# A change to a kernel

A Trainium2 kernel in Tile. Each change is traced through the code before it is run; then its result is given, and at the end why.

## The inputs

From the reference program:

~~~python
D_MODEL = 2048
BATCH = 1
SEQ = 256
DEPTH = 1
DEC_BATCH = 8
DEC_SEQ = 4
PAST_LEN = 2048
PAGE_SIZE = 128
D_MIX = 2 * D_MODEL
D_SSD = D_MIX // 2
SSD_HEAD_DIM = 64
SSD_HEADS = D_SSD // SSD_HEAD_DIM
SSD_GROUPS = 4
SSD_STATE = 128
SSD_CHUNK = 128
CONV_W = 4
CONV_DIM = D_SSD + 2 * SSD_GROUPS * SSD_STATE
D_CM = D_MIX - D_SSD
CM_GROUPS = 16
CM_GROUP_DIM = D_CM // CM_GROUPS
CM_CHUNK = 128
D_FF = -(-(8 * D_MODEL) // (3 * 256)) * 256
D_PLE = 256
D_IN = 2 * D_SSD + 2 * SSD_GROUPS * SSD_STATE + SSD_HEADS + 2 * D_CM
EPS = 1e-6
kernel_name = "hybrid_ssd_chunkmlp_decoder_step"
_first_inputs = setup_inputs
~~~

The reference program's inputs, by name, type and shape:

~~~text
x_prompt: float32 [1, 256, 2048]
x_sample: float32 [8, 4, 2048]
state_ssm: float32 [1, 8, 32, 64, 128]
state_conv: float32 [1, 8, 3, 3072]
p_prompt: float32 [1, 1, 256, 256]
p_sample: float32 [1, 8, 4, 256]
g_mix: float32 [1, 2048]
w_in: float32 [1, 2048, 9248]
conv_w: float32 [1, 4, 3072]
conv_b: float32 [1, 3072]
dt_bias: float32 [1, 32]
a_log: float32 [1, 32]
d_skip: float32 [1, 32]
g_ssd: float32 [1, 2048]
g_cm: float32 [1, 2048]
w_s: float32 [1, 16, 128, 128]
b_s: float32 [1, 16, 128]
w_out: float32 [1, 4096, 2048]
g_ffn: float32 [1, 2048]
w_gate: float32 [1, 2048, 5632]
w_up: float32 [1, 2048, 5632]
w_down: float32 [1, 5632, 2048]
g_pg: float32 [1, 2048]
w_pg: float32 [1, 2048, 2048]
w_ple: float32 [1, 256, 2048]
g_final: float32 [2048]
~~~

## The kernel

This version passes the check below.

~~~python
import math
from contextlib import ExitStack
import numpy as np
import concourse.bass as bass
import concourse.tile as tile
from concourse import mybir
from concourse._compat import with_exitstack
F32 = mybir.dt.float32
F32R = mybir.dt.float32r
I32 = mybir.dt.int32
AF = mybir.ActivationFunctionType
ALU = mybir.AluOpType
PSUM = bass.MemoryType.PSUM
P = 128
NT = 288
KD = 16
EPS = 1e-6
NSLAB = 72
GELU_A = math.sqrt(0.044715)
GELU_B = math.sqrt(2.0 / math.pi)
V_MIX, V_FFN, V_PG, V_FIN, V_SSD, V_CM, V_DSK, V_CB, V_CW = 0, 16, 32, 48, 64, 80, 96, 112, 136
NVEC = 232
C_T1, C_U, C_I, C_I4, C_RM, C_TS, C_US, C_BM = 0, 128, 256, 384, 416, 424, 552, 680
NCST = 936
@with_exitstack
def hybrid_step(ctx: ExitStack, tc: tile.TileContext, xT, wa, wd, wple, pT, vec, cst, wdt, dtal,
                sconv, h0T, wsT, wsS, bsP, bsS,
                o_y, o_ssmp, o_conv, o_ssms, o_v):
    nc = tc.nc
    cp = ctx.enter_context(tc.tile_pool(name="const", bufs=1))
    st = ctx.enter_context(tc.tile_pool(name="stream", bufs=3))
    sp = ctx.enter_context(tc.tile_pool(name="slabs", bufs=NSLAB))
    box = dict(pool=sp, tag="slab", bufs=NSLAB)
    pa = ctx.enter_context(tc.tile_pool(name="pacc", bufs=3, space=PSUM))
    pb = ctx.enter_context(tc.tile_pool(name="pbig", bufs=5, space=PSUM))
    def slab(dt=F32, name="slab"):
        return sp.tile([P, NT], dt, tag="slab", name=name)
    def tmp(name):
        return box["pool"].tile([P, NT], F32, tag=box["tag"], name=name, bufs=box["bufs"])
    def big(name="pb"):
        return pb.tile([P, 512], F32, tag="pb", name=name)
    def small(shape, name, bufs=1, dt=F32):
        return cp.tile(shape, dt, tag=name, name=name, bufs=bufs)
    def r3(ap, b):
        return ap.rearrange("p (a b) -> p a b", b=b)
    def bc_in(ap, n):
        return ap.unsqueeze(2).to_broadcast([ap.shape[0], ap.shape[1], n])
    def bc_mid(ap, n):
        return ap.unsqueeze(1).to_broadcast([ap.shape[0], n, ap.shape[1]])
    def f32(ap):
        return ap.bitcast(F32)
    def rsqrt_compact(ss, n, eps, name):
        x = small([P, 3], name + "x")
        y = small([P, 3], name + "y")
        t = small([P, 3], name + "t")
        nc.vector.tensor_scalar(x, ss, 1.0 / n, eps, op0=ALU.mult, op1=ALU.add)
        nc.vector.tensor_scalar(t.bitcast(I32), x.bitcast(I32), 1, None, op0=ALU.logical_shift_right)
        nc.vector.tensor_scalar(y.bitcast(I32), t.bitcast(I32), -1, 0x5F3759DF, op0=ALU.mult, op1=ALU.add)
        for _ in range(3):
            nc.vector.tensor_mul(t, y, y)
            nc.vector.scalar_tensor_tensor(t, t, -0.5, x, op0=ALU.mult, op1=ALU.mult)
            nc.vector.scalar_tensor_tensor(y, t, 1.5, y, op0=ALU.add, op1=ALU.mult)
        return y
    def rep4(pool, ap, eng=None):
        r = pool.tile([P, P], F32, tag="rep4", name="rep4", bufs=2 if pool is cp else 5)
        (eng or nc.gpsimd).tensor_copy(r3(r, 32), bc_mid(ap, 4))
        return r
    def rstd_compact(acc, n, eps, name):
        accs = acc if isinstance(acc, list) else [acc]
        ps = big()
        for c in range(3):
            for i, a in enumerate(accs):
                lhs = a[:, c * P:(c + 1) * P] if c < 2 else rep4(cp, a[:, 256:288], nc.vector)
                nc.tensor.matmul(ps[:, c:c + 1], lhsT=lhs, rhs=ones[:, 0:1], start=i == 0, stop=i == len(accs) - 1)
        return rsqrt_compact(ps[:, 0:3], n, eps, name)
    def bcast_tokens(r, keep_psum=False):
        ps = big()
        for c in range(2):
            nc.tensor.matmul(ps[:, c * P:(c + 1) * P], lhsT=r[:, c:c + 1].to_broadcast([P, P]),
                             rhs=ident, start=True, stop=True)
        nc.tensor.matmul(ps[:, 256:288], lhsT=r[0:32, 2:3].to_broadcast([32, P]),
                         rhs=ident[0:32, 0:32], start=True, stop=True)
        if keep_psum:
            return ps[:, :NT]
        o = slab(name="rs")
        nc.scalar.copy(o, ps[:, :NT])
        return o
    class SumSq:
        def __init__(self):
            self.acc = None
        def add(self, x, scratch=None):
            s = scratch if scratch is not None else tmp("sq") if self.acc is not None else slab(name="sq")
            nc.scalar.activation(s, x, AF.Square)
            if self.acc is None:
                self.acc = s
            else:
                nc.gpsimd.tensor_add(self.acc, self.acc, s)
    def split(x, gain=None, const=None, make=None):
        make = make or slab
        hi, lo = make(F32R, "hi"), make(F32R, "lo")
        if gain is not None:
            nc.scalar.activation(hi, x, AF.Identity, scale=gain)
            nc.vector.scalar_tensor_tensor(lo, x, gain, f32(hi), op0=ALU.mult, op1=ALU.subtract)
        elif const is not None:
            nc.scalar.activation(hi, x, AF.Copy, scale=const)
            nc.vector.scalar_tensor_tensor(lo, x, const, f32(hi), op0=ALU.mult, op1=ALU.subtract)
        else:
            nc.scalar.copy(hi, x)
            nc.vector.tensor_sub(lo, x, f32(hi))
        return hi, lo
    def load(src, k):
        raw = st.tile([P, 2048], F32, tag="raw", name="raw")
        nc.sync.dma_start(raw[:, :k * P], src.rearrange("p k m -> p (k m)"))
        return raw
    def split_w(raw, k0, n):
        w_hi = st.tile([P, 1024], F32R, tag="whi", name="whi")
        w_lo = st.tile([P, 1024], F32R, tag="wlo", name="wlo")
        a, b = w_hi[:, :n * P], w_lo[:, :n * P]
        r = raw[:, k0 * P:(k0 + n) * P]
        nc.scalar.copy(a, r)
        nc.vector.tensor_sub(b, r, f32(a))
        return w_hi, w_lo
    def mm3(ps, w, k, act, first, last):
        hi, lo = act
        wh, wl = w[0][:, k * P:(k + 1) * P], w[1][:, k * P:(k + 1) * P]
        nc.tensor.matmul(ps, lhsT=wh, rhs=hi, start=first, stop=False)
        nc.tensor.matmul(ps, lhsT=wh, rhs=lo, start=False, stop=False)
        nc.tensor.matmul(ps, lhsT=wl, rhs=hi, start=False, stop=last)
    def mtile(srcs, acts, loaded=None):
        ps = pa.tile([P, NT], F32, tag="acc", name="acc")
        total, at = len(acts), 0
        for src in srcs:
            k = src.shape[1]
            raw = loaded.pop(0) if loaded else load(src, k)
            for k0 in range(0, k, 8) if k > 11 else ((0, 6) if k > 8 else (0,)):
                n = min(8, k - k0) if k > 11 else ((6, k - 6)[k0 > 0] if k > 8 else k)
                w = split_w(raw, k0, n)
                for i in range(n):
                    mm3(ps, w, i, acts[at], at == 0, at == total - 1)
                    at += 1
        return ps
    vecs = small([P, NVEC], "vec")
    csts = small([P, NCST], "cst")
    dtals = small([P, 64], "dtal")
    scv = small([P, 24, 8, 3], "scv")
    cvo = small([P, 24, 9, 3], "cvo")
    ones = small([P, P], "ones")
    T1, U, ident = (csts[:, c:c + P] for c in (C_T1, C_U, C_I))
    I4 = csts[:, C_I4:C_I4 + 32]
    rmask = csts[:, C_RM:C_RM + 8]
    TsR, UsR = csts[0:32, C_TS:C_TS + P], csts[0:32, C_US:C_US + P]
    Ts, Us = TsR[:, 0:32], UsR[:, 0:32]
    bmask = csts[:, C_BM:C_BM + 256]
    def vcol(base, i):
        return vecs[:, base + i:base + i + 1]
    warm = small([P, 1], "warm")
    nc.gpsimd.memset(ones, 1.0)
    nc.scalar.activation(warm, ones[:, 0:1], AF.Exp)
    start = tc.tile_pool(name="start", bufs=1)
    s0 = start.__enter__()
    xin = [s0.tile([P, 4, NT], F32, name=f"xin{q}") for q in range(4)]
    wdts = s0.tile([P, KD, 32], F32, name="wdts")
    gw = s0.tile([P, KD, 32], F32, name="gw")
    cwh = small([P, 120], "cwh")
    wu = big("warm")
    for _ in range(14):
        nc.tensor.matmul(wu[:, 0:P], lhsT=ones, rhs=ones, start=True, stop=True)
    nc.scalar.dma_start(vecs, vec)
    first = []
    for q in range(4):
        nc.sync.dma_start(xin[q], xT[:, 4 * q:4 * q + 4])
        raw = st.tile([P, 2048], F32, tag="raw", name="raw")
        nc.sync.dma_start(raw[:, 0:1024].rearrange("p (m k) -> p m k", m=2),
                          wa[0:2, :, 4 * q:4 * q + 4].rearrange("m p k j -> p m (k j)"))
        first.append(raw)
        if q == 0:
            nc.sync.dma_start(wdts, wdt)
    w2 = load(wa[2], KD)
    nc.sync.dma_start(csts, cst)
    nc.sync.dma_start(dtals, dtal)
    nc.sync.dma_start(scv, sconv)
    xk = [xin[k // 4][:, k % 4] for k in range(KD)]
    n_act = []
    ps01 = [pa.tile([P, NT], F32, tag="acc", name="acc") for _ in range(2)]
    pdt = big("pdt")
    for q in range(4):
        n_act += [split(xk[k], gain=vcol(V_MIX, k)) for k in range(4 * q, 4 * q + 4)]
        w = split_w(first[q], 0, 8)
        for m in range(2):
            for k in range(4):
                mm3(ps01[m], w, 4 * m + k, n_act[4 * q + k], q == 0 and k == 0, q == 3 and k == 3)
        if q == 0:
            nc.vector.tensor_mul(gw, wdts, bc_in(vecs[:, V_MIX:V_MIX + 16], 32))
        for k in range(4):
            nc.tensor.matmul(pdt[32 * k:32 * k + 32, 0:NT], lhsT=gw[:, 4 * q + k], rhs=xk[4 * q + k],
                             start=q == 0, stop=q == 3, tile_position=(0, 32 * k))
    nc.vector.tensor_scalar_mul(cwh, vecs[:, V_CB:V_CB + 120], 0.5)
    def x_sumsq():
        sq = [s0.tile([P, 4, NT], F32, name=f"sq{q}") for q in range(4)]
        for q in range(4):
            nc.scalar.activation(sq[q], xin[q], AF.Square)
            if q % 2:
                nc.vector.tensor_add(sq[q - 1], sq[q - 1], sq[q])
        a = sq[0]
        nc.vector.tensor_add(a, a, sq[2])
        nc.vector.tensor_add(a[:, 0:2], a[:, 0:2], a[:, 2:4])
        nc.vector.tensor_add(a[:, 0], a[:, 0], a[:, 1])
        return a[:, 0]
    dt = small([P, 3, 32], "dt")
    dtA = small([P, 3, 32], "dtA")
    dtAh = small([P, 3, 32], "dtAh", dt=F32R)
    dtAl = small([P, 3, 32], "dtAl", dt=F32R)
    Ur = small([P, P], "Ur", dt=F32R)
    dec = small([P, 3, 32], "dec")
    Etm = small([P, 2, 32], "Etm")
    dec1 = small([P, 32], "dec1")
    decS = small([P, 8, 32], "decS")
    rs_box = {}
    def norm_work():
        rs_box["r"] = rstd_compact(x_sumsq(), 2048.0, EPS, "rm")
    def dt_work():
        df = s0.tile([P, 384], F32, name="dtf")
        nc.scalar.copy(df[:, 0:NT], pdt[:, 0:NT])
        nc.vector.tensor_copy(r3(df[:, NT:384], 32), bc_mid(df[:, 256:288], 3))
        pd = big("pd")
        for c in range(3):
            nc.tensor.matmul(pd[:, 32 * c:32 * c + 32], lhsT=df[:, c * P:(c + 1) * P], rhs=I4, start=True, stop=True)
        x, t, w, s = (small([P, 3, 32], "dtw" + n) for n in "xtws")
        for c in range(3):
            nc.vector.scalar_tensor_tensor(x[:, c], pd[:, 32 * c:32 * c + 32], rs_box["r"][:, c:c + 1],
                                           dtals[:, 0:32], op0=ALU.mult, op1=ALU.add)
        nc.vector.scalar_tensor_tensor(t, x, -1.0, x, op0=ALU.mult, op1=ALU.max)
        nc.scalar.activation(t, t, AF.Exp, scale=-1.0)
        nc.vector.tensor_scalar_add(w, t, 2.0)
        nc.vector.reciprocal(w, w)
        nc.vector.tensor_mul(w, w, t)
        nc.vector.tensor_mul(s, w, w)
        nc.vector.tensor_scalar_mul(t, s, 1.0 / 17.0)
        for j in (15, 13, 11, 9, 7, 5, 3):
            nc.vector.scalar_tensor_tensor(t, t, 1.0 / j, s, op0=ALU.add, op1=ALU.mult)
        nc.vector.scalar_tensor_tensor(t, t, 1.0, w, op0=ALU.add, op1=ALU.mult)
        nc.vector.tensor_scalar_max(x, x, 0.0)
        nc.vector.scalar_tensor_tensor(dt, t, 2.0, x, op0=ALU.mult, op1=ALU.add)
        ea = small([P, 32], "ea")
        nc.scalar.activation(ea, dtals[:, 32:64], AF.Exp)
        nc.vector.scalar_tensor_tensor(dtA, dt, -1.0, bc_mid(ea, 3), op0=ALU.mult, op1=ALU.mult)
        nc.vector.tensor_copy(dtAh, dtA)
        nc.vector.tensor_sub(dtAl, dtA, f32(dtAh))
        nc.scalar.copy(Ur, U)
    def decay_work():
        ps = big("pdec")
        nc.tensor.matmul(ps[:, 0:64], lhsT=U, rhs=dtA[:, 0:2], start=True, stop=True)
        nc.tensor.matmul(ps[:, 64:96], lhsT=UsR, rhs=dtA[0:32, 2], start=True, stop=True)
        nc.tensor.matmul(ps[:, 96:128], lhsT=T1, rhs=dtA[:, 1], start=True, stop=True)
        nc.tensor.matmul(ps[:, 128:160], lhsT=TsR, rhs=dtA[0:32, 2], start=True, stop=True)
        nc.tensor.matmul(ps[:, 160:192], lhsT=ones, rhs=dtA[:, 1], start=True, stop=True)
        nc.scalar.activation(dec.rearrange("p a b -> p (a b)"), ps[:, 0:96], AF.Exp)
        nc.scalar.activation(Etm.rearrange("p a b -> p (a b)"), ps[:, 96:160], AF.Exp)
        nc.scalar.activation(dec1, ps[:, 160:192], AF.Exp)
    def decay_sample():
        ps = big("pdec")
        for b in range(8):
            nc.tensor.matmul(ps[:, 192 + 32 * b:224 + 32 * b], lhsT=rmask[0:32, b:b + 1].to_broadcast([32, P]),
                             rhs=dtA[0:32, 2], start=True, stop=True)
        nc.scalar.activation(decS.rearrange("p a b -> p (a b)"), ps[:, 192:448], AF.Exp)
    sd_box = {}
    ssd_done = set()
    conv = {}
    def conv_tile(i, ps):
        rs = rs_box["rs"]
        cb = st.tile([P, 315], F32, tag="cbuf", name="cbuf", bufs=2)
        pr, sa = cb[:, 0:259], cb[:, 259:315].rearrange("p (b t) -> p b t", t=7)
        nc.gpsimd.memset(pr[:, 0:3], 0.0)
        nc.gpsimd.tensor_copy(sa[:, :, 0:3], scv[:, i])
        nc.vector.tensor_mul(pr[:, 3:259], ps[:, 0:256], rs[:, 0:256])
        nc.vector.tensor_mul(sa[:, :, 3:7], r3(ps[:, 256:288], 4), r3(rs[:, 256:288], 4))
        nc.gpsimd.tensor_copy(cvo[:, i, 0], pr[:, 256:259])
        nc.gpsimd.tensor_copy(cvo[:, i, 1:9], sa[:, :, 4:7])
        a, t = slab(name="cva"), slab(name="cvt")
        asm = r3(a[:, 256:288], 4)
        wt = [cwh[:, 24 + 4 * i + j:25 + 4 * i + j] for j in range(4)]
        nc.scalar.activation(a[:, 0:256], pr[:, 0:256], AF.Identity, scale=wt[0], bias=cwh[:, i:i + 1])
        nc.gpsimd.tensor_scalar(asm, sa[:, :, 0:4], wt[0], cwh[:, i:i + 1], op0=ALU.mult, op1=ALU.add)
        for j in range(1, 4):
            nc.vector.scalar_tensor_tensor(a[:, 0:256], pr[:, j:j + 256], wt[j], a[:, 0:256],
                                           op0=ALU.mult, op1=ALU.add)
            nc.vector.scalar_tensor_tensor(asm, sa[:, :, j:j + 4], wt[j], asm, op0=ALU.mult, op1=ALU.add)
        nc.scalar.activation(t, a, AF.Tanh)
        nc.vector.scalar_tensor_tensor(a, t, 1.0, a, op0=ALU.add, op1=ALU.mult)
        conv[i] = a
    def ssd_group(g):
        sd = sd_box["pool"]
        def T(shape, name, bufs=1, dtp=F32):
            return sd.tile(shape, dtp, tag=name, name=name, bufs=bufs)
        xs = [conv[4 * g + j] for j in range(4)]
        Bf, Cf = conv.pop(16 + g), conv.pop(20 + g)
        hs = slice(8 * g, 8 * g + 8)
        def cols(ap, c):
            return ap[:, c * P:(c + 1) * P]
        def make_R(c, hb):
            rh, rl = T([P, 512], "Rh", 2, F32R), T([P, 512], "Rl", 1, F32R)
            k = 8 * g + 4 * hb
            nc.gpsimd.tensor_mul(r3(rh, P), bc_mid(T1, 4), bc_in(f32(dtAh[:, c, k:k + 4]), P))
            for i in range(4):
                nc.scalar.activation(cols(rl, i), T1, AF.Identity, scale=f32(dtAl[:, c, k + i:k + i + 1]))
            return rh, rl
        def seg(R):
            ps = big()
            nc.tensor.matmul(ps, lhsT=Ur, rhs=R[0], start=True, stop=False)
            nc.tensor.matmul(ps, lhsT=Ur, rhs=R[1], start=False, stop=True)
            M = T([P, 512], "M", 4)
            nc.scalar.activation(M, ps, AF.Exp)
            return M
        def mask(M, c):
            nc.vector.tensor_mul(r3(M, P), r3(M, P), bc_mid(cbm[:, c], 4))
        def x_tm(src, c):
            ps = big()
            for j in range(4):
                nc.tensor.transpose(cols(ps, j), src[j], ident)
            xd = T([P, 512], "xdt", 3)
            nc.vector.tensor_mul(r3(xd, 64), r3(ps, 64), bc_in(dt[:, c, hs], 64))
            xw = T([P, 512], "xw", 2)
            nc.gpsimd.tensor_mul(r3(xw, 64), r3(xd, 64), bc_in(dec[:, c, hs], 64))
            return xd, xw
        def y_chunk(c, xd, M, yoE):
            py = big()
            for j in range(4):
                for e in range(2):
                    h = 2 * j + e
                    nc.tensor.matmul(py[64 * e:64 * e + 64, j * P:(j + 1) * P], lhsT=xd[:, h * 64:h * 64 + 64],
                                     rhs=cols(M[h // 4], h % 4), start=True, stop=yoE is None)
                if yoE is not None:
                    nc.tensor.matmul(cols(py, j), lhsT=cols(yoE, j), rhs=ident, start=False, stop=True)
            for j in range(4):
                o = cols(xs[j], c)
                nc.vector.scalar_tensor_tensor(o, o, vcol(V_DSK, 4 * g + j), cols(py, j), op0=ALU.mult, op1=ALU.add)
        def scaled(ps, e):
            o = T([P, 512], "yoE", 1)
            nc.vector.tensor_mul(r3(o, 64), r3(ps, 64), bc_in(Etm[:, e, hs], 64))
            return o
        def new_states(q):
            for i in range(4):
                b = 4 * q + i
                bm = T([P, P], "bm", 4, F32R)
                nc.scalar.activation(bm, f32(bst), AF.Identity, scale=rmask[:, b:b + 1])
                ps = big()
                nc.tensor.matmul(ps, lhsT=bm, rhs=xst, start=True, stop=True)
                nc.vector.tensor_add(h0[q][:, i], h0[q][:, i], ps)
            nc.gpsimd.dma_start(o_ssms[g, q], h0[q])
        def decay_h0(q):
            for i in range(4):
                hh = h0[q][:, i]
                nc.gpsimd.tensor_mul(r3(hh, 64), r3(hh, 64), bc_in(decS[:, 4 * q + i, hs], 64))
        h0 = []
        for q in range(2):
            t = T([P, 4, 512], "h0", 2)
            nc.gpsimd.dma_start(t, h0T[g, q])
            h0.append(t)
        brep = rep4(sd, Bf[:, 256:288])
        R0 = [make_R(0, hb) for hb in range(2)]
        xrep = [rep4(sd, xs[j][:, 256:288]) for j in range(4)]
        yield
        ps = big()
        for c in range(2):
            nc.tensor.matmul(cols(ps, c), lhsT=cols(Bf, c), rhs=cols(Cf, c), start=True, stop=True)
        nc.tensor.matmul(ps[0:32, 256:288], lhsT=Bf[:, 256:288], rhs=Cf[:, 256:288], start=True, stop=True)
        cbm = T([P, 2, P], "cbm")
        cbs = T([32, 32], "cbs")
        nc.vector.tensor_mul(cbm, r3(ps[:, 0:256], P), bc_mid(T1, 2))
        nc.vector.tensor_mul(cbs, ps[0:32, 256:288], Ts)
        M0 = [seg(r) for r in R0]
        ps = big()
        for c in range(2):
            nc.tensor.transpose(cols(ps, c), cols(Bf, c), ident)
        nc.tensor.transpose(cols(ps, 2), brep, ident)
        btm = T([P, 256], "btm")
        nc.scalar.copy(btm, ps[:, 0:256])
        bst = T([P, P], "bst", dtp=F32R)
        nc.scalar.copy(bst, ps[:, 256:384])
        nc.vector.tensor_sub(bst[64:128], ps[64:128, 256:384], f32(bst[64:128]))
        xd0, xw0 = x_tm([cols(x, 0) for x in xs], 0)
        R1 = [make_R(1, hb) for hb in range(2)]
        for m in M0:
            mask(m, 0)
        yield
        M1 = [seg(r) for r in R1]
        xd1, xw1 = x_tm([cols(x, 1) for x in xs], 1)
        ps = big()
        nc.tensor.matmul(ps, lhsT=cols(btm, 0), rhs=xw0, start=True, stop=True)
        S = T([P, 512], "S")
        nc.scalar.copy(S, ps)
        for m in M1:
            mask(m, 1)
        Rs = T([32, 8, 32], "Rs")
        nc.gpsimd.tensor_mul(Rs, bc_mid(Ts, 8), bc_in(dtA[0:32, 2, hs], 32))
        yield
        y_chunk(0, xd0, M0, None)
        ps = big()
        nc.tensor.matmul(ps, lhsT=cols(Cf, 1), rhs=S, start=True, stop=True)
        yoE = scaled(ps, 0)
        nc.gpsimd.tensor_mul(r3(S, 64), r3(S, 64), bc_in(dec1[:, hs], 64))
        ps = big()
        nc.tensor.matmul(ps, lhsT=cols(btm, 1), rhs=xw1, start=True, stop=True)
        nc.vector.tensor_add(S, S, ps)
        nc.gpsimd.dma_start(o_ssmp[:, 512 * g:512 * g + 512], S)
        ps = big()
        nc.tensor.matmul(ps[0:32, 0:256], lhsT=Us, rhs=Rs.rearrange("p a b -> p (a b)"), start=True, stop=True)
        Msm = T([32, 8, 32], "Msm")
        nc.scalar.activation(Msm.rearrange("p a b -> p (a b)"), ps[0:32, 0:256], AF.Exp)
        xdr, xwr = x_tm(xrep, 2)
        Cb = T([P, 8, 32], "Cb")
        nc.gpsimd.tensor_mul(Cb, bc_mid(Cf[:, 256:288], 8), bmask.rearrange("p (a b) -> p a b", b=32))
        nc.gpsimd.tensor_mul(Msm, Msm, bc_mid(cbs, 8))
        yield
        y_chunk(1, xd1, M1, yoE)
        po = big()
        for b in (0, 2, 4, 6, 1, 3, 5, 7):
            q = 32 * (b // 2)
            nc.tensor.matmul(po[q:q + 32, :], lhsT=Cb[:, b], rhs=h0[b // 4][:, b % 4], start=b % 2 == 0,
                             stop=b % 2 == 1, tile_position=(0, q))
        yoS = scaled(po, 1)
        xst = T([P, 512], "xst", dtp=F32R)
        nc.scalar.copy(xst, xwr)
        for q in (32, 96):
            nc.gpsimd.tensor_sub(xst[q:q + 32], xwr[q:q + 32], f32(xst[q:q + 32]))
        decay_h0(0)
        yield
        py = big()
        for j in range(4):
            for e in range(2):
                h = 2 * j + e
                nc.tensor.matmul(py[64 * e:64 * e + 64, j * 32:j * 32 + 32], lhsT=xdr[0:32, h * 64:h * 64 + 64],
                                 rhs=Msm[:, h], start=True, stop=False, tile_position=(0, 64 * e))
            nc.tensor.matmul(py[:, j * 32:j * 32 + 32], lhsT=cols(yoS, j), rhs=I4, start=False, stop=True)
        for j in range(4):
            o = xs[j][:, 256:288]
            nc.vector.scalar_tensor_tensor(o, o, vcol(V_DSK, 4 * g + j), py[:, j * 32:j * 32 + 32],
                                           op0=ALU.mult, op1=ALU.add)
        new_states(0)
        decay_h0(1)
        yield
        new_states(1)
        ssd_done.add(g)
    ycat = [None] * 32
    def z_tile(i, ps, grp):
        zr, t = slab(name="zr"), slab(name="zt")
        nc.vector.tensor_mul(zr, ps, rs_box["rs"])
        nc.scalar.activation(t, zr, AF.Tanh, scale=0.5)
        nc.vector.scalar_tensor_tensor(zr, t, 1.0, zr, op0=ALU.add, op1=ALU.mult)
        y = conv[i]
        nc.gpsimd.tensor_mul(y, y, zr)
        grp.add(y, scratch=t)
    def y_norm_a(g, grp):
        return g, rstd_compact(grp.acc, 512.0, 4.0 * EPS, "rg")
    def y_norm_b(g, r):
        rb = bcast_tokens(r)
        for j in range(4):
            i = 4 * g + j
            y = conv.pop(i)
            nc.vector.tensor_mul(y, y, rb)
            ycat[i] = split(y, gain=vcol(V_SSD, i))
    def gelu2(ps):
        v, t = slab(name="ge"), tmp("gt")
        nc.vector.tensor_mul(v, ps, rs_box["rs"])
        nc.scalar.activation(t, v, AF.Square, scale=GELU_A)
        nc.vector.scalar_tensor_tensor(t, t, 1.0, v, op0=ALU.add, op1=ALU.mult)
        nc.scalar.activation(t, t, AF.Tanh, scale=GELU_B)
        nc.vector.scalar_tensor_tensor(v, t, 1.0, v, op0=ALU.add, op1=ALU.mult)
        return v, t
    vS = small([P, KD, 32], "vS")
    sS_box = [None]
    vv = {}
    ss = {}
    def v_tile(i, ps, nv):
        v, t = gelu2(ps)
        nv.add(v, scratch=t)
        nc.gpsimd.tensor_scalar_mul(vS[:, i], v[:, 256:288], vcol(V_CM, i))
        nc.gpsimd.tensor_scalar_mul(v[:, 0:256], v[:, 0:256], vcol(V_CM, i))
        vv[i] = v
    def spatial_weights(mp):
        bss = mp.tile([P, KD, 4], F32, name="bss")
        wss = mp.tile([P, KD, 4, 4], F32, name="wss")
        w = mp.tile([P, KD, P], F32, name="wsr")
        b = mp.tile([P, KD, P], F32, name="bsr")
        nc.gpsimd.dma_start(bss, bsS)
        nc.gpsimd.dma_start(wss, wsS)
        nc.gpsimd.dma_start(w, wsT)
        nc.gpsimd.dma_start(b.rearrange("p a b -> p (a b)"), bsP[0:1].partition_broadcast(P))
        nc.gpsimd.tensor_mul(w, w, bc_mid(T1, KD))
        return bss, wss, w, b
    def spatial(nv, mp, bss, wss, w, b):
        sS = sS_box[0] = mp.tile([P, KD, 32], F32, name="sS")
        r = rstd_compact(nv.acc, 2048.0, 4.0 * EPS, "rv")
        vts = {}
        def to_tokens(g):
            v = vv.pop(g)
            ps = big()
            for c in range(2):
                nc.tensor.transpose(ps[:, c * P:(c + 1) * P], v[:, c * P:(c + 1) * P], ident)
            vts[g] = slab(name="vt")
            nc.vector.tensor_mul(r3(vts[g][:, 0:256], P), r3(ps[:, 0:256], P), bc_in(r[:, 0:2], P))
        def mix(g):
            vt = vts.pop(g)
            ps = big()
            for c in range(2):
                nc.tensor.matmul(ps[:, c * P:(c + 1) * P], lhsT=vt[:, c * P:(c + 1) * P], rhs=w[:, g],
                                 start=True, stop=True)
            ss[g] = slab(name="s")
            nc.vector.tensor_add(r3(ss[g][:, 0:256], P), r3(ps[:, 0:256], P), bc_mid(b[:, g], 2))
        yield
        for g in range(2):
            to_tokens(g)
        rb = bcast_tokens(r)
        nc.vector.tensor_mul(vS, vS, bc_mid(rb[:, 256:288], KD))
        nc.gpsimd.dma_start(o_v, vS)
        v4 = vS.rearrange("p g (b t) -> p g b t", t=4)
        s4 = sS.rearrange("p g (b t) -> p g b t", t=4)
        tm = mp.tile([P, KD, 8], F32, name="tm")
        for t in range(4):
            o = s4[:, :, :, t]
            for s_ in range(t + 1):
                nc.gpsimd.tensor_mul(tm, v4[:, :, :, s_], bc_in(wss[:, :, t, s_], 8))
                nc.gpsimd.tensor_add(o, tm, o if s_ else bc_in(bss[:, :, t], 8))
        yield
        for g in range(2, KD, 2):
            mix(g - 2)
            to_tokens(g)
            mix(g - 1)
            to_tokens(g + 1)
            yield
        mix(KD - 2)
        mix(KD - 1)
    def u_tile(i, u):
        s = ss.pop(i)
        nc.gpsimd.tensor_copy(s[:, 256:288], sS_box[0][:, i])
        nc.gpsimd.tensor_mul(u, u, s)
        ycat[16 + i] = split(u, const=0.5)
    side = []
    def advance(n=1):
        for _ in range(n):
            while side:
                try:
                    next(side[0])
                    break
                except StopIteration:
                    side.pop(0)
    order = []
    for g in range(4):
        order += [16 + g, 20 + g] + list(range(4 * g, 4 * g + 4))
    wait = []
    for m, i in enumerate(order):
        ps = ps01[m] if m < 2 else mtile([wa[m]], n_act, [w2] if m == 2 else None)
        if m == 0:
            norm_work()
        if m == 2:
            rs_box["rs"] = bcast_tokens(rs_box["r"])
        wait.append((i, ps))
        if m >= 2:
            for t in wait:
                conv_tile(*t)
            wait = []
        if m == 2:
            dt_work()
            start.__exit__(None, None, None)
            sd_pool = tc.tile_pool(name="ssd", bufs=1)
            sd_box["pool"] = sd_pool.__enter__()
        if m == 3:
            decay_work()
        if m == 4:
            decay_sample()
        if i < 16 and i % 4 == 3:
            side.append(ssd_group(i // 4))
        advance(1)
    nc.gpsimd.dma_start(o_conv, cvo)
    pend = None
    for g in range(4):
        grp = SumSq()
        for j in range(4):
            i = 4 * g + j
            ps = mtile([wa[24 + i]], n_act)
            advance(1)
            while g not in ssd_done:
                advance(1)
            z_tile(i, ps, grp)
            if j == 1 and pend:
                mid = y_norm_a(*pend)
            if j == 2 and pend:
                y_norm_b(*mid)
        pend = (g, grp)
    advance(100)
    nv = SumSq()
    for i in range(2):
        ps = mtile([wa[56 + i]], n_act)
        v_tile(i, ps, nv)
        if i == 0:
            mid = y_norm_a(*pend)
    y_norm_b(*mid)
    sd_pool.__exit__(None, None, None)
    hp = ctx.enter_context(tc.tile_pool(name="hp", bufs=1))
    h = hp.tile([P, KD, NT], F32, name="h")
    mlp_pool = tc.tile_pool(name="mlp", bufs=1)
    mp = mlp_pool.__enter__()
    sw = spatial_weights(mp)
    box.update(pool=hp, tag="tmp", bufs=9)
    for q in range(4):
        nc.gpsimd.dma_start(h[:, 4 * q:4 * q + 4], xT[:, 4 * q:4 * q + 4])
    for m in range(KD):
        ps = mtile([wa[40 + m]], ycat[:16])
        nc.vector.tensor_add(h[:, m], h[:, m], ps)
    for i in range(2, KD):
        ps = mtile([wa[56 + i]], n_act)
        v_tile(i, ps, nv)
    side.append(spatial(nv, mp, *sw))
    us = []
    for i in range(KD):
        ps = mtile([wa[72 + i]], n_act)
        us.append(gelu2(ps)[0])
        advance(1)
        while us and ss and i - len(us) + 1 in ss:
            k = i - len(us) + 1
            u_tile(k, us.pop(0))
    advance(100)
    for k in range(KD - len(us), KD):
        u_tile(k, us.pop(0))
    mlp_pool.__exit__(None, None, None)
    fp = ctx.enter_context(tc.tile_pool(name="ffn", bufs=12))
    def extra(dt, name):
        return fp.tile([P, NT], dt, tag="extra", name=name)
    nf = SumSq()
    f_act = []
    for m in range(KD):
        ps = mtile([wa[88 + m]], ycat[16:])
        nc.vector.tensor_add(h[:, m], h[:, m], ps)
        f_act.append(split(h[:, m], gain=vcol(V_FFN, m)))
        nf.add(h[:, m])
    ple = []
    def embedding():
        pin = hp.tile([P, 2, NT], F32, name="pin")
        nc.gpsimd.dma_start(pin, pT)
        p_act = [split(pin[:, k]) for k in range(2)]
        for q in range(2):
            raw = st.tile([P, 2048], F32, tag="raw", name="raw")
            nc.sync.dma_start(raw, wple[q])
            for c in range(2):
                w = split_w(raw, 8 * c, 8)
                for j in range(4):
                    ps = big()[:, 0:NT]
                    for k in range(2):
                        mm3(ps, w, 2 * j + k, p_act[k], k == 0, k == 1)
                    o = slab(name="ple")
                    nc.scalar.copy(o, ps)
                    ple.append(o)
    ng = SumSq()
    g_act = []
    rs = None
    for half in range(2):
        hid = []
        for m in range(22):
            mm = 22 * half + m
            pg = mtile([wa[104 + 2 * mm]], f_act)
            pu = None
            if rs is None:
                r = rstd_compact(nf.acc, 2048.0, EPS, "rf")
                pu = mtile([wa[105 + 2 * mm]], f_act)
                rs = bcast_tokens(r)
            G, t, u = tmp("G"), tmp("Gt"), tmp("Up")
            nc.vector.tensor_mul(G, pg, rs)
            nc.scalar.activation(t, G, AF.Tanh, scale=0.5)
            nc.vector.scalar_tensor_tensor(G, t, 1.0, G, op0=ALU.add, op1=ALU.mult)
            if pu is None:
                pu = mtile([wa[105 + 2 * mm]], f_act)
            nc.vector.scalar_tensor_tensor(u, pu, 0.5, rs, op0=ALU.mult, op1=ALU.mult)
            nc.gpsimd.tensor_mul(u, u, G)
            hid.append(split(u, make=extra if m >= 16 else None))
        for m in range(KD):
            ps = mtile([wd[half, m, :, 0:11], wd[half, m, :, 11:22]], hid)
            nc.vector.tensor_add(h[:, m], h[:, m], ps)
            if half == 1:
                g_act.append(split(h[:, m], gain=vcol(V_PG, m)))
                ng.add(h[:, m])
                if m == 9:
                    embedding()
    no = SumSq()
    wait, rs = [], None
    for m in range(KD):
        wait.append(mtile([wa[192 + m]], g_act))
        if m == 0:
            r = rstd_compact(ng.acc, 2048.0, EPS, "rp")
            continue
        if rs is None:
            rs = bcast_tokens(r)
        for k in range(m + 1 - len(wait), m + 1):
            ps = wait.pop(0)
            G = tmp("pgG")
            nc.vector.tensor_mul(G, ps, rs)
            nc.scalar.activation(G, G, AF.Tanh, scale=0.5)
            nc.vector.scalar_tensor_tensor(G, G, 1.0, ple[k], op0=ALU.add, op1=ALU.mult)
            nc.vector.scalar_tensor_tensor(h[:, k], G, 0.5, h[:, k], op0=ALU.mult, op1=ALU.add)
            if k < KD - 1:
                no.add(h[:, k], scratch=G)
            else:
                nc.scalar.activation(G, h[:, k], AF.Square)
            nc.gpsimd.tensor_scalar_mul(h[:, k], h[:, k], vcol(V_FIN, k))
    r = rstd_compact([no.acc, G], 2048.0, EPS, "ro")
    rs = bcast_tokens(r, keep_psum=True)
    rp = slab(name="rsb")
    nc.scalar.copy(rp, rs)
    for q in range(8):
        hq = h[:, 2 * q:2 * q + 2]
        if q % 3 == 2:
            nc.gpsimd.tensor_mul(hq, hq, bc_mid(rp, 2))
        else:
            nc.vector.tensor_mul(hq, hq, bc_mid(rs, 2))
        (nc.sync if q % 2 else nc.scalar).dma_start(o_y[:, 2 * q:2 * q + 2], hq)
def _consts():
    c = np.zeros((P, NCST), np.float32)
    i = np.arange(P)
    c[:, C_T1:C_T1 + P] = i[:, None] <= i[None, :]
    c[:, C_U:C_U + P] = i[:, None] > i[None, :]
    c[:, C_I:C_I + P] = i[:, None] == i[None, :]
    tok = i % 32
    c[:, C_I4:C_I4 + 32] = tok[:, None] == np.arange(32)[None, :]
    c[:, C_RM:C_RM + 8] = (tok // 4)[:, None] == np.arange(8)[None, :]
    a = np.arange(32)
    same = (a[:, None] // 4) == (tok[None, :] // 4)
    c[0:32, C_TS:C_TS + P] = same & (a[:, None] <= tok[None, :])
    c[0:32, C_US:C_US + P] = same & (a[:, None] > tok[None, :])
    c[:, C_BM:C_BM + 256] = ((a[None, :] // 4) == np.arange(8)[:, None]).reshape(1, 256)
    return c
def _tiles(w):
    k, m = w.shape
    return w.reshape(k // P, P, m // P, P).transpose(2, 1, 0, 3)
def _cols(v):
    return v.reshape(-1, P).T
def _layout(a):
    f = {k: np.asarray(v) for k, v in a.items()}
    x = np.concatenate([f["x_prompt"].reshape(256, 2048), f["x_sample"].reshape(32, 2048)])
    p = np.concatenate([f["p_prompt"].reshape(256, 256), f["p_sample"].reshape(32, 256)])
    w_in = f["w_in"][0]
    wi = _tiles(np.concatenate([w_in[:, :5120], w_in[:, 5152:]], axis=1))
    z, xbc, u, v = wi[0:16], wi[16:40], wi[40:56], wi[56:72]
    wo = f["w_out"][0]
    gu = np.stack([_tiles(f["w_gate"][0]), _tiles(f["w_up"][0])], axis=1).reshape(88, P, 16, P)
    xbc = xbc[[t for g in range(4) for t in [16 + g, 20 + g] + list(range(4 * g, 4 * g + 4))]]
    wa = np.concatenate([xbc, z, _tiles(wo[:2048]), v, u, _tiles(wo[2048:]), gu,
                         _tiles(f["w_pg"][0])])
    dn = f["w_down"][0]
    wd = np.stack([_tiles(dn[:2816]), _tiles(dn[2816:])])
    wple = _tiles(f["w_ple"][0]).reshape(2, 8, P, 2, P).transpose(0, 2, 1, 3, 4).reshape(2, P, 2048)
    cw = f["conv_w"][0].reshape(4, 24, P).transpose(2, 1, 0).reshape(P, 96)
    vec = np.concatenate([_cols(f["g_mix"][0]), _cols(f["g_ffn"][0]), _cols(f["g_pg"][0]), _cols(f["g_final"]),
                          _cols(f["g_ssd"][0]), _cols(f["g_cm"][0]), _cols(np.repeat(f["d_skip"][0], 64)),
                          _cols(f["conv_b"][0]), cw], axis=1)
    dtal = np.broadcast_to(np.concatenate([f["dt_bias"][0], f["a_log"][0]]), (P, 64))
    h0 = f["state_ssm"][0].transpose(3, 0, 1, 2).reshape(P, 2, 4, 4, 512).transpose(3, 1, 0, 2, 4)
    ws = f["w_s"][0]
    bs = f["b_s"][0]
    out = dict(
        xT=x.T.reshape(16, P, NT).transpose(1, 0, 2), wa=wa, wd=wd, wple=wple,
        pT=p.T.reshape(2, P, NT).transpose(1, 0, 2), vec=vec, cst=_consts(),
        wdt=w_in[:, 5120:5152].reshape(16, P, 32).transpose(1, 0, 2), dtal=dtal,
        sconv=f["state_conv"][0].reshape(8, 3, 24, P).transpose(3, 2, 0, 1), h0T=h0,
        wsT=ws.transpose(2, 0, 1), wsS=np.broadcast_to(ws[:, :4, :4], (P, 16, 4, 4)),
        bsP=bs.reshape(1, 2048), bsS=np.broadcast_to(bs[:, :4], (P, 16, 4)),
    )
    return {k: np.ascontiguousarray(v) for k, v in out.items()}
_INS = ["xT", "wa", "wd", "wple", "pT", "vec", "cst", "wdt", "dtal", "sconv", "h0T", "wsT", "wsS", "bsP", "bsS"]
_OUTS = [((P, 16, NT), "float32"), ((P, 2048), "float32"), ((P, 24, 9, 3), "float32"),
         ((4, 2, P, 4, 512), "float32"), ((P, 16, 32), "float32")]
def kernel(**inputs):
    import concourse.bacc as _bacc
    from concourse.bass_utils import run_bass_kernel_spmd as _run
    lay = _layout(inputs)
    nc = _bacc.Bacc("TRN2", target_bir_lowering=False, num_devices=1)
    arrays, args = {}, []
    for name in _INS:
        a = lay[name]
        arrays[f"in_{name}_dram"] = a
        args.append(nc.dram_tensor(f"in_{name}_dram", a.shape, mybir.dt.from_np(a.dtype), kind="ExternalInput").ap())
    for i, (shape, dtype) in enumerate(_OUTS):
        dt = mybir.dt.from_np(np.dtype(dtype))
        args.append(nc.dram_tensor(f"out_{i}_dram", shape, dt, kind="ExternalOutput").ap())
    with tile.TileContext(nc) as tc:
        hybrid_step(tc, *args)
    r = _run(nc, [arrays], core_ids=[0])
    y, ssmp, cv, ssms, v = (np.asarray(r.results[0][f"out_{i}_dram"]) for i in range(len(_OUTS)))
    y = y.transpose(2, 1, 0).reshape(NT, 2048)
    ssm_p = ssmp.reshape(P, 32, 64).transpose(1, 2, 0)[None, None]
    cv = cv.transpose(2, 3, 1, 0).reshape(9, 3, 3072)
    ssm_s = ssms.transpose(1, 3, 0, 4, 2).reshape(8, 4, 8, 64, P).reshape(8, 32, 64, P)[None]
    vs = v.transpose(2, 1, 0).reshape(8, 4, 2048)[None]
    return tuple(np.ascontiguousarray(t) for t in (
        y[:256].reshape(1, 256, 2048), y[256:].reshape(8, 4, 2048), ssm_p, cv[0:1][None], ssm_s, cv[1:][None], vs))
~~~

## The check

Each version is built for the chip and then run in the instruction-level simulator with its race detector on. The run must end, and the outputs must be finite and agree with the reference within bounds. A version can fail by a data race, a semaphore race, a deadlock, NaN or inf, wrong values, a read of memory that it has not written, or a refusal by the build. The simulator fills memory that was never written with NaN and refuses most reads of bytes that still belong to an earlier tile. Tile gives a tile its slot at its first write; tiles of one tag take their slots in the order in which the code first writes them, while other ready work may be reordered; a deadlock over slots is found when the kernel is built.

## Change 1, to the kernel above

~~~diff
--- before.py
+++ after.py
@@ -15,7 +15,7 @@
 NT = 288
 KD = 16
 EPS = 1e-6
-NSLAB = 72
+SLOTS = dict(ah=16, al=16, slab=34, rs=2, sacc=2, ta=2, td=2)
 GELU_A = math.sqrt(0.044715)
 GELU_B = math.sqrt(2.0 / math.pi)
 V_MIX, V_FFN, V_PG, V_FIN, V_SSD, V_CM, V_DSK, V_CB, V_CW = 0, 16, 32, 48, 64, 80, 96, 112, 136
@@ -29,14 +29,11 @@
     nc = tc.nc
     cp = ctx.enter_context(tc.tile_pool(name="const", bufs=1))
     st = ctx.enter_context(tc.tile_pool(name="stream", bufs=3))
-    sp = ctx.enter_context(tc.tile_pool(name="slabs", bufs=NSLAB))
-    box = dict(pool=sp, tag="slab", bufs=NSLAB)
+    sp = ctx.enter_context(tc.tile_pool(name="slabs", bufs=1))
     pa = ctx.enter_context(tc.tile_pool(name="pacc", bufs=3, space=PSUM))
     pb = ctx.enter_context(tc.tile_pool(name="pbig", bufs=5, space=PSUM))
-    def slab(dt=F32, name="slab"):
-        return sp.tile([P, NT], dt, tag="slab", name=name)
-    def tmp(name):
-        return box["pool"].tile([P, NT], F32, tag=box["tag"], name=name, bufs=box["bufs"])
+    def slab(dt=F32, name="slab", tag="slab"):
+        return sp.tile([P, NT], dt, tag=tag, name=name, bufs=SLOTS[tag])
     def big(name="pb"):
         return pb.tile([P, 512], F32, tag="pb", name=name)
     def small(shape, name, bufs=1, dt=F32):
@@ -49,11 +46,14 @@
         return ap.unsqueeze(1).to_broadcast([ap.shape[0], n, ap.shape[1]])
     def f32(ap):
         return ap.bitcast(F32)
-    def rsqrt_compact(ss, n, eps, name):
+    def rsqrt_compact(ss, n, eps, name, part=None):
         x = small([P, 3], name + "x")
         y = small([P, 3], name + "y")
         t = small([P, 3], name + "t")
-        nc.vector.tensor_scalar(x, ss, 1.0 / n, eps, op0=ALU.mult, op1=ALU.add)
+        if part is None:
+            nc.vector.tensor_scalar(x, ss, 1.0 / n, eps, op0=ALU.mult, op1=ALU.add)
+        else:
+            nc.vector.scalar_tensor_tensor(x, ss, 1.0 / n, part, op0=ALU.mult, op1=ALU.add)
         nc.vector.tensor_scalar(t.bitcast(I32), x.bitcast(I32), 1, None, op0=ALU.logical_shift_right)
         nc.vector.tensor_scalar(y.bitcast(I32), t.bitcast(I32), -1, 0x5F3759DF, op0=ALU.mult, op1=ALU.add)
         for _ in range(3):
@@ -65,14 +65,14 @@
         r = pool.tile([P, P], F32, tag="rep4", name="rep4", bufs=2 if pool is cp else 5)
         (eng or nc.gpsimd).tensor_copy(r3(r, 32), bc_mid(ap, 4))
         return r
-    def rstd_compact(acc, n, eps, name):
-        accs = acc if isinstance(acc, list) else [acc]
+    def sum_compact(acc):
         ps = big()
         for c in range(3):
-            for i, a in enumerate(accs):
-                lhs = a[:, c * P:(c + 1) * P] if c < 2 else rep4(cp, a[:, 256:288], nc.vector)
-                nc.tensor.matmul(ps[:, c:c + 1], lhsT=lhs, rhs=ones[:, 0:1], start=i == 0, stop=i == len(accs) - 1)
-        return rsqrt_compact(ps[:, 0:3], n, eps, name)
+            lhs = acc[:, c * P:(c + 1) * P] if c < 2 else rep4(cp, acc[:, 256:288], nc.vector)
+            nc.tensor.matmul(ps[:, c:c + 1], lhsT=lhs, rhs=ones[:, 0:1], start=True, stop=True)
+        return ps[:, 0:3]
+    def rstd_compact(acc, n, eps, name, part=None):
+        return rsqrt_compact(sum_compact(acc), n, eps, name, part)
     def bcast_tokens(r, keep_psum=False):
         ps = big()
         for c in range(2):
@@ -82,22 +82,26 @@
                          rhs=ident[0:32, 0:32], start=True, stop=True)
         if keep_psum:
             return ps[:, :NT]
-        o = slab(name="rs")
+        o = slab(name="rs", tag="rs")
         nc.scalar.copy(o, ps[:, :NT])
         return o
+    LONG = ("ah", "al")
     class SumSq:
         def __init__(self):
             self.acc = None
         def add(self, x, scratch=None):
-            s = scratch if scratch is not None else tmp("sq") if self.acc is not None else slab(name="sq")
+            if self.acc is None:
+                self.acc = slab(name="sacc", tag="sacc")
+                nc.scalar.activation(self.acc, x, AF.Square)
+                return
+            s = scratch if scratch is not None else slab(name="sq", tag="ta")
             nc.scalar.activation(s, x, AF.Square)
-            if self.acc is None:
-                self.acc = s
-            else:
-                nc.gpsimd.tensor_add(self.acc, self.acc, s)
-    def split(x, gain=None, const=None, make=None):
-        make = make or slab
-        hi, lo = make(F32R, "hi"), make(F32R, "lo")
+            nc.gpsimd.tensor_add(self.acc, self.acc, s)
+    def split(x, gain=None, const=None, make=None, tags=("slab", "slab")):
+        if make is None:
+            hi, lo = slab(F32R, "hi", tags[0]), slab(F32R, "lo", tags[1])
+        else:
+            hi, lo = make(F32R, "hi"), make(F32R, "lo")
         if gain is not None:
             nc.scalar.activation(hi, x, AF.Identity, scale=gain)
             nc.vector.scalar_tensor_tensor(lo, x, gain, f32(hi), op0=ALU.mult, op1=ALU.subtract)
@@ -184,7 +188,7 @@
     ps01 = [pa.tile([P, NT], F32, tag="acc", name="acc") for _ in range(2)]
     pdt = big("pdt")
     for q in range(4):
-        n_act += [split(xk[k], gain=vcol(V_MIX, k)) for k in range(4 * q, 4 * q + 4)]
+        n_act += [split(xk[k], gain=vcol(V_MIX, k), tags=LONG) for k in range(4 * q, 4 * q + 4)]
         w = split_w(first[q], 0, 8)
         for m in range(2):
             for k in range(4):
@@ -276,7 +280,7 @@
         nc.vector.tensor_mul(sa[:, :, 3:7], r3(ps[:, 256:288], 4), r3(rs[:, 256:288], 4))
         nc.gpsimd.tensor_copy(cvo[:, i, 0], pr[:, 256:259])
         nc.gpsimd.tensor_copy(cvo[:, i, 1:9], sa[:, :, 4:7])
-        a, t = slab(name="cva"), slab(name="cvt")
+        a, t = slab(name="cva"), slab(name="cvt", tag="ta")
         asm = r3(a[:, 256:288], 4)
         wt = [cwh[:, 24 + 4 * i + j:25 + 4 * i + j] for j in range(4)]
         nc.scalar.activation(a[:, 0:256], pr[:, 0:256], AF.Identity, scale=wt[0], bias=cwh[:, i:i + 1])
@@ -443,7 +447,7 @@
         ssd_done.add(g)
     ycat = [None] * 32
     def z_tile(i, ps, grp):
-        zr, t = slab(name="zr"), slab(name="zt")
+        zr, t = slab(name="zr", tag="td"), slab(name="zt", tag="ta")
         nc.vector.tensor_mul(zr, ps, rs_box["rs"])
         nc.scalar.activation(t, zr, AF.Tanh, scale=0.5)
         nc.vector.scalar_tensor_tensor(zr, t, 1.0, zr, op0=ALU.add, op1=ALU.mult)
@@ -459,22 +463,22 @@
             y = conv.pop(i)
             nc.vector.tensor_mul(y, y, rb)
             ycat[i] = split(y, gain=vcol(V_SSD, i))
-    def gelu2(ps):
-        v, t = slab(name="ge"), tmp("gt")
+    def gelu2(ps, v):
+        t = slab(name="gt", tag="ta")
         nc.vector.tensor_mul(v, ps, rs_box["rs"])
         nc.scalar.activation(t, v, AF.Square, scale=GELU_A)
         nc.vector.scalar_tensor_tensor(t, t, 1.0, v, op0=ALU.add, op1=ALU.mult)
         nc.scalar.activation(t, t, AF.Tanh, scale=GELU_B)
         nc.vector.scalar_tensor_tensor(v, t, 1.0, v, op0=ALU.add, op1=ALU.mult)
         return v, t
-    vS = small([P, KD, 32], "vS")
+    vS_box = [None]
     sS_box = [None]
     vv = {}
     ss = {}
     def v_tile(i, ps, nv):
-        v, t = gelu2(ps)
+        v, t = gelu2(ps, slab(name="ge"))
         nv.add(v, scratch=t)
-        nc.gpsimd.tensor_scalar_mul(vS[:, i], v[:, 256:288], vcol(V_CM, i))
+        nc.gpsimd.tensor_scalar_mul(vS_box[0][:, i], v[:, 256:288], vcol(V_CM, i))
         nc.gpsimd.tensor_scalar_mul(v[:, 0:256], v[:, 0:256], vcol(V_CM, i))
         vv[i] = v
     def spatial_weights(mp):
@@ -489,6 +493,7 @@
         nc.gpsimd.tensor_mul(w, w, bc_mid(T1, KD))
         return bss, wss, w, b
     def spatial(nv, mp, bss, wss, w, b):
+        vS = vS_box[0]
         sS = sS_box[0] = mp.tile([P, KD, 32], F32, name="sS")
         r = rstd_compact(nv.acc, 2048.0, 4.0 * EPS, "rv")
         vts = {}
@@ -586,24 +591,26 @@
                 mid = y_norm_a(*pend)
             if j == 2 and pend:
                 y_norm_b(*mid)
+            if j == 0 and g == 3:
+                advance(100)
+                sd_pool.__exit__(None, None, None)
+                hp = ctx.enter_context(tc.tile_pool(name="hp", bufs=1))
+                h = hp.tile([P, KD, NT], F32, name="h")
+                mlp_pool = tc.tile_pool(name="mlp", bufs=1)
+                mp = mlp_pool.__enter__()
+                vS_box[0] = mp.tile([P, KD, 32], F32, name="vS")
+                for q in range(4):
+                    nc.gpsimd.dma_start(h[:, 4 * q:4 * q + 4], xT[:, 4 * q:4 * q + 4])
+                sw = spatial_weights(mp)
         pend = (g, grp)
-    advance(100)
     nv = SumSq()
     for i in range(2):
         ps = mtile([wa[56 + i]], n_act)
-        v_tile(i, ps, nv)
         if i == 0:
             mid = y_norm_a(*pend)
-    y_norm_b(*mid)
-    sd_pool.__exit__(None, None, None)
-    hp = ctx.enter_context(tc.tile_pool(name="hp", bufs=1))
-    h = hp.tile([P, KD, NT], F32, name="h")
-    mlp_pool = tc.tile_pool(name="mlp", bufs=1)
-    mp = mlp_pool.__enter__()
-    sw = spatial_weights(mp)
-    box.update(pool=hp, tag="tmp", bufs=9)
-    for q in range(4):
-        nc.gpsimd.dma_start(h[:, 4 * q:4 * q + 4], xT[:, 4 * q:4 * q + 4])
+        else:
+            y_norm_b(*mid)
+        v_tile(i, ps, nv)
     for m in range(KD):
         ps = mtile([wa[40 + m]], ycat[:16])
         nc.vector.tensor_add(h[:, m], h[:, m], ps)
@@ -614,7 +621,7 @@
     us = []
     for i in range(KD):
         ps = mtile([wa[72 + i]], n_act)
-        us.append(gelu2(ps)[0])
+        us.append(gelu2(ps, hp.tile([P, NT], F32, tag="u", name="u", bufs=4))[0])
         advance(1)
         while us and ss and i - len(us) + 1 in ss:
             k = i - len(us) + 1
@@ -623,7 +630,7 @@
     for k in range(KD - len(us), KD):
         u_tile(k, us.pop(0))
     mlp_pool.__exit__(None, None, None)
-    fp = ctx.enter_context(tc.tile_pool(name="ffn", bufs=12))
+    fp = ctx.enter_context(tc.tile_pool(name="ffn", bufs=10))
     def extra(dt, name):
         return fp.tile([P, NT], dt, tag="extra", name=name)
     nf = SumSq()
@@ -631,13 +638,17 @@
     for m in range(KD):
         ps = mtile([wa[88 + m]], ycat[16:])
         nc.vector.tensor_add(h[:, m], h[:, m], ps)
-        f_act.append(split(h[:, m], gain=vcol(V_FFN, m)))
+        f_act.append(split(h[:, m], gain=vcol(V_FFN, m), tags=LONG))
         nf.add(h[:, m])
     ple = []
     def embedding():
-        pin = hp.tile([P, 2, NT], F32, name="pin")
-        nc.gpsimd.dma_start(pin, pT)
-        p_act = [split(pin[:, k]) for k in range(2)]
+        def keep(dt, name):
+            return hp.tile([P, NT], dt, tag="u", name=name, bufs=4)
+        p_act = []
+        for k in range(2):
+            pin = hp.tile([P, NT], F32, tag="g2", name="pin", bufs=3)
+            nc.gpsimd.dma_start(pin, pT[:, k])
+            p_act.append(split(pin, make=keep))
         for q in range(2):
             raw = st.tile([P, 2048], F32, tag="raw", name="raw")
             nc.sync.dma_start(raw, wple[q])
@@ -647,7 +658,7 @@
                     ps = big()[:, 0:NT]
                     for k in range(2):
                         mm3(ps, w, 2 * j + k, p_act[k], k == 0, k == 1)
-                    o = slab(name="ple")
+                    o = fp.tile([P, NT], F32, tag="ple", name="ple", bufs=16)
                     nc.scalar.copy(o, ps)
                     ple.append(o)
     ng = SumSq()
@@ -663,7 +674,8 @@
                 r = rstd_compact(nf.acc, 2048.0, EPS, "rf")
                 pu = mtile([wa[105 + 2 * mm]], f_act)
                 rs = bcast_tokens(r)
-            G, t, u = tmp("G"), tmp("Gt"), tmp("Up")
+            G = hp.tile([P, NT], F32, tag="g2", name="G", bufs=3)
+            t, u = slab(name="Gt", tag="ta"), slab(name="Up", tag="td")
             nc.vector.tensor_mul(G, pg, rs)
             nc.scalar.activation(t, G, AF.Tanh, scale=0.5)
             nc.vector.scalar_tensor_tensor(G, t, 1.0, G, op0=ALU.add, op1=ALU.mult)
@@ -671,12 +683,12 @@
                 pu = mtile([wa[105 + 2 * mm]], f_act)
             nc.vector.scalar_tensor_tensor(u, pu, 0.5, rs, op0=ALU.mult, op1=ALU.mult)
             nc.gpsimd.tensor_mul(u, u, G)
-            hid.append(split(u, make=extra if m >= 16 else None))
+            hid.append(split(u, make=extra if m >= 17 else None))
         for m in range(KD):
             ps = mtile([wd[half, m, :, 0:11], wd[half, m, :, 11:22]], hid)
             nc.vector.tensor_add(h[:, m], h[:, m], ps)
             if half == 1:
-                g_act.append(split(h[:, m], gain=vcol(V_PG, m)))
+                g_act.append(split(h[:, m], gain=vcol(V_PG, m), tags=LONG))
                 ng.add(h[:, m])
                 if m == 9:
                     embedding()
@@ -691,19 +703,22 @@
             rs = bcast_tokens(r)
         for k in range(m + 1 - len(wait), m + 1):
             ps = wait.pop(0)
-            G = tmp("pgG")
+            G = hp.tile([P, NT], F32, tag="g2", name="G", bufs=3)
             nc.vector.tensor_mul(G, ps, rs)
             nc.scalar.activation(G, G, AF.Tanh, scale=0.5)
             nc.vector.scalar_tensor_tensor(G, G, 1.0, ple[k], op0=ALU.add, op1=ALU.mult)
             nc.vector.scalar_tensor_tensor(h[:, k], G, 0.5, h[:, k], op0=ALU.mult, op1=ALU.add)
             if k < KD - 1:
                 no.add(h[:, k], scratch=G)
+                if k == KD - 2:
+                    part = small([P, 3], "part")
+                    nc.vector.tensor_scalar(part, sum_compact(no.acc), 1.0 / 2048.0, EPS, op0=ALU.mult, op1=ALU.add)
             else:
                 nc.scalar.activation(G, h[:, k], AF.Square)
             nc.gpsimd.tensor_scalar_mul(h[:, k], h[:, k], vcol(V_FIN, k))
-    r = rstd_compact([no.acc, G], 2048.0, EPS, "ro")
+    r = rstd_compact(G, 2048.0, EPS, "ro", part)
     rs = bcast_tokens(r, keep_psum=True)
-    rp = slab(name="rsb")
+    rp = slab(name="rsb", tag="rs")
     nc.scalar.copy(rp, rs)
     for q in range(8):
         hq = h[:, 2 * q:2 * q + 2]
@@ -780,7 +795,7 @@
     for i, (shape, dtype) in enumerate(_OUTS):
         dt = mybir.dt.from_np(np.dtype(dtype))
         args.append(nc.dram_tensor(f"out_{i}_dram", shape, dt, kind="ExternalOutput").ap())
-    with tile.TileContext(nc) as tc:
+    with tile.TileContext(nc, schedule_with_timeline_sim=True) as tc:
         hybrid_step(tc, *args)
     r = _run(nc, [arrays], core_ids=[0])
     y, ssmp, cv, ssms, v = (np.asarray(r.results[0][f"out_{i}_dram"]) for i in range(len(_OUTS)))
~~~

### Trace

1. The diff, in order.
   - `NSLAB=72` becomes the table `SLOTS`: ah 16, al 16, slab 34, rs 2, sacc 2, ta 2, td 2.
   - `tmp` and `box` go; `slab` takes a tag.
   - `rsqrt_compact` gains `part`; `sum_compact` is split out, so `rstd_compact` takes a single accumulator.
   - `bcast_tokens` writes tag rs. `SumSq` always allocates its own sacc, with ta for scratch. `split` takes tags.
   - n_act, f_act and g_act go to ah/al. The conv, z and gelu temporaries go to ta/td.
   - `vS` moves from const into the mlp pool.
   - hp, mlp and the h loads move to g==3, j==0. `v_tile` follows y_norm_a/b.
   - u moves to hp tag u (4). ffn goes from 12 to 10 bufs. pin and G use hp g2 (3); ple uses ffn (16); hid's extra starts at m>=17.
   - The last norm uses `part`; rsb uses tag rs. The context gets `schedule_with_timeline_sim=True`.

2. Names. Does any line still use `tmp`, `box` or the old `vS`? The sq, gt, G, Gt, Up and pgG sites are all rewritten. `spatial` opens with `vS = vS_box[0]`, and `v_tile` writes `vS_box[0][:, i]`. The box is filled at g==3, j==0, before `v_tile(0)`. All 16 columns are written by v_tiles 0..15 before `spatial` multiplies vS. Bound and written in time.

3. Space: const. vec 928, cst 3744, dtal 256, scv 2304, cvo 2592, ones 512, warm 32, cwh 480, five dt-like tiles 1920, Ur 512, Etm 256, dec1 128, decS 1024, dtw 1536, ea 128, rep4 1024, 18 rsqrt tiles 576, part 32: 17984 B.

4. Space: rest. Stream is raw 24576, whi/wlo 24576, cbuf 2560: 51712. Slabs are 74*1152 = 85248. Base: 154944.
   - ssd: Rh 4096, Rl 2048, M 8192, xdt 6144, xw 4096, yoE 2048, bm 2048, h0 16384, rep4 2560, cbm 1024, cbs 128, btm 1024, bst 512, S 2048, Rs, Msm and Cb 3072, xst 2048: 57472. Total 212416.
   - The Trainium skill's SBUF page puts the usable room at about 208 KiB. The margin is about 400 B. The earlier version held 212128, so growth is only 288 B.
   - start is 42496. hp is 18432+4608+3456 = 26496; with mlp 22272 the phase total is 203712. hp with ffn (11520+18432) gives 211392.
   All phases fit, ssd tightly.

5. Tag slab, conv and z phases. Can 34 run out? Conv makes at most 24 tiles.
   - y_norm_b(0), at g=1: 16 conv, at most 4 B/C tiles of groups 2 and 3, and 8 new: at most 28.
   - y_norm_b(1): 12 conv, 8 ycat, 2 B/C, 8 new: at most 30.
   - y_norm_b(2): 8+16+8, at most 32, ending at 4+24 = 28.
   Room remains here.

6. Tag slab, the tight point. At i=0, `v_tile(0)` adds one: 29. At i=1 `y_norm_b` runs first. Tile 12: 31, then 30 once y is released; 13: 32, 31; 14: 33, 32; 15: 34, 33. Then `v_tile(1)` makes 34. The next slab write is `v_tile(2)`, placed after the sixteen wa[40+m] tiles that read and free ycat[:16]. None of those mtiles needs a slab, so the wait is satisfiable.

7. Tag slab, spatial. Sixteen v. At i=1, vt 0 and 1 replace v0 and v1. At i=2 mix(0) and mix(1) run, then u_tile(0) and u_tile(1): 12 v, 2 vt, 4 hi/lo = 18. At i=9 all are mixed: 20 hi/lo and 6 s = 26. At i=15: 30 plus s plus 2 = 33. Does tag u exceed 4? At i=2 three u are pending; at i=3 both pending are consumed; later one at a time. The peak is 3.

8. Tag slab, ffn. ycat[16:] holds 32 until wa[88+15]; f_act uses ah/al. hid m=0..16 takes 34, and m=17..21 takes 10 of extra's 10. The second half's hid waits for the first half's down products, earlier in code. The embedding runs at m==9 while all 34 are held: its hi/lo use u (4 exactly, the old u being consumed), pin uses g2 and outputs use ple (16). No slab is needed there.

9. ah/al. f_act's first write follows wa[72+15], the last reader of n_act. g_act's follows the half-1 gates and ups, the last readers of f_act. Down products read hid only. Each set of 16 is free in time.

10. rs, sacc, ta, td, g2. rs: `rs_box["rs"]` holds one slot until u 15, and each rb rotates through the other. sacc: grp g lives to j==1 of g+1, so two; nv's first write comes after `y_norm_a` of group 3, with grp 2 already released. ta and td temporaries end within their function; each call's ta tile is last read by its own gpsimd or vector op. In the last loop, G at k=15 outlives the loop, one of three. No cyclic wait is formed.

11. SumSq. Could the first add lose a value? `self.acc` is written by the Square of x and returns; later adds square into s and add. The scratch t passed in the first call is unused by then, since v was finished before. Same sum as before.

12. The last norm. `part` = sum(0..14)/2048+EPS is taken at k == KD-2, after `no.add(h[:,14])`, so it covers 15 tiles. x = G's sum/2048 + part. The operands of the scalar_tensor_tensor are one PSUM tensor and one SBUF tensor, and the PSUM page allows at most one PSUM tensor input on VectorE. The three matmuls go to separate columns with start=True and nothing accumulating, so a cleared bit harms nothing.

13. Pools. Does hp reuse ssd memory too early? The generators have finished before `sd_pool.__exit__`, and Tile orders the new h, wsr and vS writes behind ssd's accessors, including the `o_ssms` DMAs. The o_v DMA reads vS before mlp exits in code. The late tag u in hp appears with mlp above it, as "tmp" did, and g2 with ffn above it. xT feeds h unchanged.

14. The scheduling flag. It changes the order among ready work; dependencies and the per-tag first-write order remain. The printed lines do not show its implementation, so it counts only as a small uncertainty.

15. Weighing: no fault found. The riskiest access is `v_tile(1)`, the 34th slab, closed by `y_norm_b(*mid)` standing before it; next is the ssd margin of about 400 B. The forecast is a pass, with a build refusal or slot deadlock as the residual risk.

Verdict before the run: it passes the check (chance of passing: 85 in 100).

### Result

The version passed the check.

## Why change 1 passed

A near version deadlocked:

~~~text
DeadlockException: Deadlock detected!
Tile lo_4577 (needed by I-4579, InstTensorScalarPtr from kernel.py::107) is waiting for a slot of tag 'slab' of pool 'slabs' (bufs=34); all of that tag's slots are held by cva_2880, ge_4452, ge_4543, hi_3655, hi_3660, hi_3665, hi_3670, hi_3970, hi_3975, hi_3980, hi_3985, hi_4307, hi_4312, hi_4317, hi_4322, hi_4561, hi_4566, hi_4571, hi_4576, lo_3656, lo_3661, lo_3666, lo_3671, lo_3971, lo_3976, lo_3981, lo_3986, lo_4308, lo_4313, lo_4318, lo_4323, lo_4562, lo_4567, lo_4572.
[cut]
~~~

From that version to this one:

~~~diff
--- before.py
+++ after.py
@@ -607,8 +607,9 @@
     for i in range(2):
         ps = mtile([wa[56 + i]], n_act)
-        v_tile(i, ps, nv)
         if i == 0:
             mid = y_norm_a(*pend)
-    y_norm_b(*mid)
+        else:
+            y_norm_b(*mid)
+        v_tile(i, ps, nv)
     for m in range(KD):
         ps = mtile([wa[40 + m]], ycat[:16])
~~~

The tightest place is tag `slab`, with 34 slots, in the two-tile v loop. After `y_norm_b` for group 2, 28 slots are held: 24 hi/lo tiles and the 4 y tiles of group 3. `v_tile(0)` makes 29. `else: y_norm_b(*mid)` then runs before the second v tile. For each y it first writes hi and lo, and y is released after lo reads it. The peaks are therefore 31, 32, 33 and 34, ending at 33, and `v_tile(1)` takes slot 34. `v_tile(2)` is written only after the `wa[40 + m]` products have read and freed `ycat[:16]`.

In the near version both v tiles come first, so the split starts from 30 and its last lo needs a 35th slot. The message shows exactly that: two `ge`, 16 `hi`, 15 `lo` and `cva_2880` hold all 34, and `lo_4577` waits. The last `cva` is likely the y that this lo itself must read. The `ge` tiles wait for `spatial`, written later in code.

The rule is in the message and the stated Tile behaviour: a tile gets its slot at its first write, in code order per tag, and waits until a holder is released.

On a chip. No chip run of this version is shown, and a pass in the simulator leaves that open.

The trace in hindsight. The forecast was right. Step 6 decided it: 29 held, peaks 31 to 34, then 34 again; the message's list of 34 holders matches that count with one more `ge`.

Step 10 is false in "ta and td temporaries end within their function": `gelu2` returns its ta tile `t`, and `v_tile` uses it again in `nv.add(v, scratch=t)`. The two ta slots still suffice, since that add comes before the next ta write in code.

Step 14 rested on a scheduler that is not printed. The pass settles, for this build and simulator run, that flag and the tight margin of step 4, whose bytes recount correctly to 212416.

To carry over. When a shared slot pool is cut and split by tag, count the held slots at each first write in code order, including the old tile still held while its hi and lo replacements are written, and check which later code frees the long-lived holders.
